# A change to a kernel

A Trainium2 kernel in raw Bass for eight cores. Each change is traced through the code before it is run; then its result is given, and at the end why.

## The inputs

From the reference program:

~~~python
D_MODEL = 1024
BATCH = 16
SEQ = 2048
DEPTH = 1
DEC_BATCH = 16
DEC_SEQ = 64
PAST_LEN = 4096
CHUNK = 64
N_MEM = 256
H_A = 8
DH_A = 64
BAND_CHUNKS = 8
WIN_A = BAND_CHUNKS * CHUNK
REL_CLIP = 128
H_B = 4
DH_B = 64
H_M = 4
DH_M = 128
D_A = H_A * DH_A
D_B = H_B * 2 * DH_B
D_M = H_M * DH_M
N_BRANCH = 3
D_IN = 3 * D_A + 3 * D_B + D_M + N_BRANCH * D_MODEL
D_FF = 2816
CONV_W = 3
Q_BLOCK = 128
EPS = 1e-6
NEG_INF = -1e30
def setup_inputs(seed: int = 0) -> dict:
    key = jax.random.key(seed)
    ks = iter(jax.random.split(key, 40))
    def nrm(shape, scale=1.0):
        return jax.random.normal(next(ks), shape, jnp.float32) * scale
    a_buf = min(WIN_A, PAST_LEN)
    return {
        "x_prompt": nrm((BATCH, SEQ, D_MODEL)),
        "x_sample": nrm((DEC_BATCH, DEC_SEQ, D_MODEL)),
        "mem_prompt": nrm((BATCH, N_MEM, D_MODEL)),
        "cache_a_k": nrm((DEPTH, DEC_BATCH, a_buf, H_A, DH_A)),
        "cache_a_v": nrm((DEPTH, DEC_BATCH, a_buf, H_A, DH_A)),
        "cache_b_k": nrm((DEPTH, DEC_BATCH, PAST_LEN, H_B, 2 * DH_B)),
        "cache_b_v": nrm((DEPTH, DEC_BATCH, PAST_LEN, H_B, 2 * DH_B)),
        "cache_mem_k": nrm((DEPTH, DEC_BATCH, N_MEM, H_M, DH_M)),
        "cache_mem_v": nrm((DEPTH, DEC_BATCH, N_MEM, H_M, DH_M)),
        "state_ffn_conv": nrm((DEPTH, DEC_BATCH, CONV_W - 1, D_FF)),
        "g_mix": 1.0 + nrm((DEPTH, D_MODEL), 0.02),
        "w_in": nrm((DEPTH, D_MODEL, D_IN), D_MODEL ** -0.5),
        "b_gate": nrm((DEPTH, N_BRANCH * D_MODEL), 0.02),
        "rel_bias": nrm((DEPTH, H_A, 2 * REL_CLIP + 1), 0.1),
        "lam_q": nrm((DEPTH, 2, DH_B), 0.1),
        "lam_k": nrm((DEPTH, 2, DH_B), 0.1),
        "g_sub": 1.0 + nrm((DEPTH, 2 * DH_B), 0.02),
        "g_mem": 1.0 + nrm((DEPTH, D_MODEL), 0.02),
        "w_mem_kv": nrm((DEPTH, D_MODEL, 2 * D_M), D_MODEL ** -0.5),
        "w_oa": nrm((DEPTH, D_A, D_MODEL), D_A ** -0.5),
        "w_ob": nrm((DEPTH, D_B, D_MODEL), D_B ** -0.5),
        "w_om": nrm((DEPTH, D_M, D_MODEL), D_M ** -0.5),
        "w_out": nrm((DEPTH, D_MODEL, D_MODEL), D_MODEL ** -0.5),
        "g_ffn": 1.0 + nrm((DEPTH, D_MODEL), 0.02),
        "w_up": nrm((DEPTH, D_MODEL, 2 * D_FF), D_MODEL ** -0.5),
        "w_conv": nrm((DEPTH, CONV_W, D_FF), CONV_W ** -0.5),
        "b_conv": nrm((DEPTH, D_FF), 0.02),
        "w_down": nrm((DEPTH, D_FF, D_MODEL), D_FF ** -0.5),
        "g_final": 1.0 + nrm((D_MODEL,), 0.02),
    }
~~~

## The kernel

This version passes the check below. Parts that the changes do not touch are left out, as marked.

~~~python
import numpy as np
from contextlib import ExitStack
import concourse.bass as bass
import concourse.mybir as mybir
from concourse.bass_utils import run_bass_kernel_spmd
F32 = mybir.dt.float32
BF16 = mybir.dt.bfloat16
AF = mybir.ActivationFunctionType
ALU = mybir.AluOpType
AX = mybir.AxisListType
D = 1024
KD = 8
SEQ = 2048
TS = 512
NSTEP = SEQ // TS
DFF = 2816
NFF = 22
LPAST = 4096
# ... lines 19 to 25 stand in the diff
        self.handle = handle
        self.count = 0
class Values:
# ... lines 29 to 39 left out
    def up(self, name, *events):
        s = self.sema(name)
        s.count += 1
        for ev in events:
            self.events[ev] = (name, s.count)
        return s.handle, 1
    def up_dma(self, name, *events):
        s = self.sema(name)
        s.count += 16
        for ev in events:
            self.events[ev] = (name, s.count)
        return s.handle, 16
# ... lines 52 to 55 left out
    def number(self, kind, key):
        of = self.numbers.setdefault(kind, {})
        of[key] = len(of)
        return of[key]
# ... lines 60 to 68 left out
    def wait_ge(self, *event):
        if self.values.known is None:
            return
        name, value = self.values.known.events[event]
        if self.passed.get(name, 0) < value:
            self.passed[name] = value
            self.e.wait_ge(self.values.sema(name).handle, value)
def build_nc():
    known = None
    for _ in range(2):
# ... lines 79 to 84 left out
def program(nc, es, v):
    pe, act, dve, pool, sp = [Engine(e, v) for e in (nc.tensor, nc.scalar, nc.vector, nc.gpsimd, nc.sync)]
    def din(name, shape):
        return nc.dram_tensor(name, list(shape), F32, kind="ExternalInput").ap()
    def dout(name, shape):
        return nc.dram_tensor(name, list(shape), F32, kind="ExternalOutput").ap()
    def sb(name, shape, dt):
        return es.enter_context(nc.sbuf_tensor("s_" + name, list(shape), dt))
    xp = din("xp", [2, SEQ, D]); xs = din("xs", [2, 64, D]); memp = din("memp", [2, 256, D])
# ... lines 94 to 100 left out
    g4 = din("g4", [4, 128, D])
# ... lines 102 to 119 left out
    biasB0 = sb("biasB0", [128, 2, 16], F32)
    rbfar = sb("rbfar", [128, 8], F32); nrb = sb("nrb", [128, 8], F32)
    bg = sb("bg", [128, 24], F32); wc = sb("wc", [128, NFF, 3], F32); bc = sb("bc", [128, NFF], F32)
    gsubs = sb("gsubs", [128, 1], F32); gsubr = sb("gsubr", [128, 128], F32); nlam = sb("nlam", [128, 1], F32); lams = sb("lams", [128, 2], F32)
# ... lines 124 to 130 stand in the diff
    omT = sb("omT", [128, 4, TS], BF16)
    oaT, obT = U[:, 12:16, :], U[:, 16:20, :]
    ring = sb("ring", [128, NRING, RING_COLS], BF16)
    pT = sb("pT", [128, 4, 2, 512], BF16)
    onorm = sb("onorm", [128, 2, 4, 128], BF16)
    zr = sb("zr", [128, 2, 8], F32); zl = sb("zl", [128, 2, 4], F32); ssb = sb("ssb", [128, 2, 4], F32)
    wk = sb("wk", [128, 6, 512], F32)
    abuf = sb("abuf", [128, 3, 514], F32)
    ahist = sb("ahist", [128, 2, NFF, 2], F32)
    stg = sb("stg", [128, 3, 512], F32)
    xn = sb("xn", [128, 2, D], BF16)
    stat = sb("stat", [128, 64], F32)
# ... lines 143 to 145 left out
    psall = es.enter_context(nc.psum_tensor("ps", [128, 8, 512], F32))
    ps = [psall[:, i, :] for i in range(8)]
    psT = ps[7].bitcast(BF16)
    qaT = lambda c: U[:, c, :]
    qbT = lambda h: U[:, 4 + h, :]
    qmT = lambda h: U[:, 8 + h, :]
    SAMPLE = 8
    prompt = lambda n: n < SAMPLE
# ... lines 154 to 182 stand in the diff
            return [(0, KD, 512, w_cols(w_in, i * 512, 512), 128, 512)]
        if kind == "mg":
            parts = [(512 * j, 4, 128, w_cols(w, i * 128, 128), 128, 128) for j, w in enumerate((w_oa, w_ob, w_om))]
            return parts + [(1536 + bb * 128, KD, 128, w_cols(w_in, 3584 + bb * 1024 + i * 128, 128), 128, 384) for bb in range(3)]
        if kind == "out":
            return [(0, KD, 512, w_cols(w_out, i * 512, 512), 128, 512)]
# ... lines 189 to 197 stand in the diff
        g = v.number("gemm", key)
        if g >= 7:
            pe.wait_ge("free", g - 7)
        return ps[g % 7]
# ... lines 202 to 205 left out
    def bank(key):
        return ps[v.of("gemm", key) % 7]
    def freed(key):
        return ("free", v.of("gemm", key))
# ... lines 210 to 212 left out
        kind, n, i = key[0], key[1], key[2]
# ... lines 214 to 219 left out
        return staged(key) and key[0] in ("tva", "tvb", "tmv")
    def t_norm(kind, n, i, tsz):
        u = norm_no[(kind, n, i)]
        w = v.number("bank7", ("norm", u))
        pe.wait_ge("xn", u)
        if w:
            pe.wait_ge("bank7", w - 1)
        for k in range(KD):
# ... lines 228 to 233 stand in the diff
        if kind in ("mix", "mem"):
            act.wait_ge("xin", kind, n, i)
# ... lines 236 to 245 stand in the diff
        act.wait_ge("lnq", u)
        act.e.activation(out=r, in_=r, func=AF.Exp, scale=-0.5).then_inc(*v.up("a_stat", ("rstd", u)))
    def a_hT(kind, n, i, c0, tsz):
        u = norm_no[(kind, n, i)]
        if by_act(i):
# ... lines 251 to 271 stand in the diff
        if by_act(key[2]):
            act.wait_ge("full", key)
            if s >= 3:
                act.wait_ge("stored", s - 3)
                if v.has("vcopy", s - 3):
                    act.wait_ge("vcopy", s - 3)
            act.e.activation(out=stg[0:tsz, s % 3, 0:ncol], in_=bk[0:tsz, 0:ncol], func=AF.Copy
                             ).then_inc(*v.up("a_stg", ("stg", s), ("ev", key), freed(key)))
        act.wait_ge("stg", s)
        act.e.dma_start(out=dst, in_=stg[0:tsz, s % 3, 0:ncol]).then_inc(*v.up_dma("stored%d" % (s % 3), ("stored", s)))
    def d_stage(key, bk, tsz, ncol):
        s = v.of("stg", key)
        if not by_act(key[2]):
            dve.wait_ge("full", key)
            if s >= 3:
                dve.wait_ge("stored", s - 3)
                if v.has("vcopy", s - 3):
                    dve.wait_ge("vcopy", s - 3)
            dve.e.tensor_copy(out=stg[0:tsz, s % 3, 0:ncol], in_=bk[0:tsz, 0:ncol]
                              ).then_inc(*v.up("d_stg", ("stg", s), ("ev", key), freed(key)))
    def p_copy(key, dst, tsz):
        s = v.of("stg", key)
        pool.wait_ge("stg", s)
        pool.e.tensor_copy(out=dst, in_=stg[0:tsz, s % 3, :].rearrange("p (h d) -> p h d", h=dst.shape[1])).then_inc(*v.up("p_vcopy", ("vcopy", s), ("vrow", key)))
    def t_fm(key, wv, c0, K, rhs, ncols, kpart=128):
        bk = begin(key)
        for k in range(K):
            m = pe.e.matmul(bk[:, 0:ncols], lhsT=wv[0:kpart, k, c0:c0 + 128], rhs=rhs(k), start=(k == 0), stop=(k == K - 1))
        m.then_inc(*v.up("pe_gemm", ("full", key)))
    def t_tm(key, lhs, tsz, wv, ncol, K, waits=None):
        bk = begin(key)
        for k in range(K):
            if waits is not None:
                pe.wait_ge(*waits(k))
            m = pe.e.matmul(bk[0:tsz, 0:ncol], lhsT=lhs(k), rhs=wv[:, k, 0:ncol], start=(k == 0), stop=(k == K - 1))
        m.then_inc(*v.up("pe_gemm", ("full", key)))
    def t_slot(n, key):
# ... lines 309 to 381 stand in the diff
        if kind == "kb":
            return kbT[:, c, (n % 4) * TS:(n % 4 + 1) * TS] if prompt(n) else kbT[:, c, 0:128]
        return U[:, {"qa": 0, "qb": 4, "qm": 8}[kind] + c, 0:ntok(n)]
# ... lines 385 to 388 left out
        if kind in ("tka", "tva"):
# ... lines 390 to 393 left out
        for kind, g in PROJ:
# ... lines 395 to 398 left out
    def t_proj(n):
        t_wait_hT("mix", n)
        for kind, g, fm, tm in proj_parts(n):
            t_slot(n, ("in", g))
            wv = wview(n, ("in", g), 0, KD, 512)
# ... lines 404 to 414 left out
        for kind, g, fm, tm in proj_parts(n):
# ... lines 416 to 430 left out
        for kind, g, fm, tm in proj_parts(n):
# ... lines 432 to 447 left out
        for kind in ("va", "vb"):
# ... lines 449 to 489 left out
    def t_qk(n, its, i):
        kind, h, kt, j, q0, q1, u, first, last = its[i]
        s = 2 * (i % 2)
        if i >= 2:
            pe.wait_ge("exp", n, i - 2)
# ... lines 495 to 501 stand in the diff
            for x in range(2):
                r = slice(64 * x, 64 * x + 64)
                kT = kaT[r, h, (kt % 8) * 128:(kt % 8) * 128 + 128] if kind == "A" else kbT[r, h, kt * 128:(kt + 1) * 128]
                m = pe.e.matmul(ps[s + x][:, q0:q1], lhsT=kT, rhs=U[r, h + (0 if kind == "A" else 4), q0:q1], start=True, stop=True)
        m.then_inc(*v.up("pe_qk", ("qk", n, i)))
    def t_pv(n, its, i, opened):
        kind, h, kt, j, q0, q1, u, first, last = its[i]
        w = v.number("pT", (n, i))
        if first:
            for b in range(O_BANKS[kind]):
                g = v.number("obank", (n, u, b))
                if g >= 3:
                    pe.wait_ge("ofree", g - 3)
        pe.wait_ge("p", n, i)
# ... lines 516 to 522 stand in the diff
                                start=fresh, stop=last, skip_group_check=True)
        m.then_inc(*v.up("pe_pv", ("pv", n, i), ("pfree", w), *([("o", n, u)] if last else [])))
# ... lines 525 to 531 left out
    def t_attn(n):
        its = items(n)
        all_free()
        for kind in ("ka", "kb"):
            for c in range(4):
                pe.wait_ge("ev", (kind, n, c))
        for kind in ("tva", "tvb"):
# ... lines 539 to 553 left out
    def a_exp(n, its, i):
        kind, h, kt, j, q0, q1, u, first, last = its[i]
# ... lines 556 to 569 left out
        c0, bias = (max(q0, 256), biasB0[:, 1, o:o + 1]) if h == 0 else (q0, biasB[:, h, o:o + 1])
# ... lines 571 to 584 left out
    def d_mask(n, its, i):
        kind, h, kt, j, q0, q1, u, first, last = its[i]
# ... lines 587 to 598 left out
        kind, h = UNITS[u]
# ... lines 600 to 664 left out
    def p_attn(n):
        its = items(n)
        for i, (kind, h, kt, j, q0, q1, u, first, last) in enumerate(its):
            if kind == "A" and j < 3:
                cc = 64 * (2 * j + 1)
# ... lines 670 to 686 left out
    def t_qk_m(its, i, tag, qc):
        kind, h, m, mt, q0, q1, u, first, last = its[i]
# ... lines 689 to 692 left out
    def t_pv_m(its, i, tag):
        kind, h, m, mt, q0, q1, u, first, last = its[i]
# ... lines 695 to 759 left out
        bb, kind, j = x
# ... lines 761 to 769 left out
    def a_kT(x):
        if by_act(k_no[x]):
            k_ready(act, x)
            dst, src = k_dst(x)
            act.e.activation(out=dst, in_=src, func=AF.Copy
                             ).then_inc(*v.up("a_kT", ("kT", k_no[x]), ("bank7", v.of("bank7", ("k", x)))))
    def d_kT(x):
        if not by_act(k_no[x]):
            k_ready(dve, x)
            dst, src = k_dst(x)
            dve.e.tensor_copy(out=dst, in_=src).then_inc(*v.up("d_kT", ("kT", k_no[x]), ("bank7", v.of("bank7", ("k", x)))))
    def p_kin(x):
        bb, kind, j = x
        q = k_no[x]
        src = {"A": cak, "B": cbk, "M": cmk}[kind][bb, j * 128:(j + 1) * 128, :]
# ... lines 785 to 795 left out
        src = {"A": cav, "B": cbv}[kind][bb, j * 128:(j + 1) * 128, :]
# ... lines 797 to 799 left out
    def t_sA(bb):
# ... lines 801 to 812 left out
        for j in range(5):
            last, nk = j == 4, 64 if j == 4 else 128
# ... lines 815 to 836 left out
            for h in range(8):
                vv = va[0:64, bb, h, 0:64] if last else vtile[:, v_no[x] % 2, h * 64:(h + 1) * 64]
# ... lines 839 to 841 left out
            pe.e.matmul(ps[1][:, 0:512], lhsT=ones[0:nk, :], rhs=pS(w)[0:nk, 0:512], start=(j == 0), stop=last,
                        skip_group_check=True
# ... lines 844 to 883 left out
    def t_sB(bb):
        qc = bb * 64
        def qk(kt):
            last, nk = kt == 32, 64 if kt == 32 else 128
# ... lines 888 to 904 left out
        def pv(kt):
            last, nk = kt == 32, 64 if kt == 32 else 128
# ... lines 907 to 913 left out
            for h in range(4):
                for m in range(2):
                    g = m * 4 + h
                    vv = vb[0:64, bb, h, 0:128] if last else vtile[:, v_no[x] % 2, h * 128:(h + 1) * 128]
                    pe.e.matmul(ps[0][:, g * 64:(g + 1) * 64], lhsT=vv, rhs=pS(w)[0:nk, g * 64:(g + 1) * 64],
                                start=(kt == 0 and g == 0), stop=last, skip_group_check=True)
            pe.e.matmul(ps[1][:, 0:512], lhsT=ones[0:nk, :], rhs=pS(w)[0:nk, 0:512], start=(kt == 0), stop=last,
                        skip_group_check=True
                        ).then_inc(*v.up("pe_pv", ("pfree", w), ("soz", "B", bb, kt), *([] if last else [("vuse", v_no[x])])))
        qk(0)
        for kt in range(33):
# ... lines 925 to 931 left out
        for kt in range(33):
# ... lines 933 to 954 left out
        for kt in range(33):
# ... lines 956 to 1005 left out
    def t_merge(n):
# ... lines 1007 to 1009 left out
        for f in range(8):
# ... lines 1011 to 1015 left out
            elif f == 0:
                for bb in range(2):
                    pe.wait_ge("dout", ("sb", bb), 3)
# ... lines 1019 to 1025 left out
        so = [wview(n, ("out", cg), 0, KD, 512) for cg in range(2)]
        for cg in range(2):
            t_slot(n, ("out", cg))
# ... lines 1029 to 1034 stand in the diff
        c = ntok(n)
        for f in range(8):
            for bb in range(3):
                key = ("gt", n, f, bb)
                act.wait_ge("full", key)
# ... lines 1040 to 1045 left out
                act.e.activation(out=wk[:, (f % 2) * 3 + bb, 0:c], in_=bank(key)[:, 0:c], func=AF.Sigmoid,
                                 bias=bg[:, bb * 8 + f:bb * 8 + f + 1]).then_inc(*v.up("a_gate", ("gate", n, f, bb), freed(key)))
    def d_merge(n):
        c = ntok(n)
        for f in range(8):
            for bb, kind in enumerate(("oa", "ob", "om")):
# ... lines 1052 to 1054 left out
                dve.wait_ge("full", key)
                dve.e.tensor_tensor(out=g, in0=bank(key)[:, 0:c], in1=g, op=ALU.mult).then_inc(*v.up("d_gate", ("gmul", n, f, bb), freed(key)))
        for i, (c0, tsz) in enumerate(tiles(n)):
# ... lines 1058 to 1063 stand in the diff
    def p_merge(n):
        c = ntok(n)
        p_cast(24)
        for f in range(8):
            g = [wk[:, (f % 2) * 3 + bb, 0:c] for bb in range(3)]
            pool.wait_ge("gmul", n, f, 1)
            pool.e.tensor_tensor(out=g[0], in0=g[0], in1=g[1], op=ALU.add).then_inc(*v.up("p_m", ("m01", n, f)))
            pool.wait_ge("gmul", n, f, 2)
            pool.wait_ge("m01", n, f)
# ... lines 1073 to 1090 stand in the diff
                v.number("stg", key)
                bk = begin(key)
                pe.wait_ge("hist", n, NFF - 1, hb)
# ... lines 1094 to 1106 stand in the diff
            a_hT("ffn", n, i, c0, tsz)
        for c in range(NFF):
            key, s = ("ua", n, c), c % 3
            act.wait_ge("full", key)
            if c >= 3:
                act.wait_ge("conv", n, c - 3)
                act.wait_ge("hist", n, c - 3, segs(n)[-1][2])
            elif n:
                act.wait_ge("conv", n - 1, NFF - 3 + (c - (NFF % 3)) % 3)
                act.wait_ge("hist", n - 1, NFF - 1, segs(n - 1)[-1][2])
            for q0, m, hb in segs(n):
                a0 = q0 + 2 * hb + 2
                x = act.e.activation(out=abuf[:, s, a0:a0 + m], in_=bank(key)[:, q0:q0 + m], func=AF.Copy)
            x.then_inc(*v.up("a_up", ("a", n, c), freed(key)))
# ... lines 1121 to 1126 stand in the diff
                s = v.of("stg", key)
                act.wait_ge("full", key)
                act.wait_ge("stored", s - 3)
                if v.has("vcopy", s - 3):
                    act.wait_ge("vcopy", s - 3)
                act.e.activation(out=stg[0:NFF, s % 3, 0:256], in_=bank(key)[0:NFF, 0:256], func=AF.Copy
                                 ).then_inc(*v.up("a_stg", ("stg", s), freed(key)))
                act.wait_ge("stg", s)
                dst = (pconv[n // 4] if prompt(n) else sconv[hb]).rearrange("j (c p) -> c j p", p=128)
                act.e.dma_start(out=dst, in_=stg[0:NFF, s % 3, 0:256].rearrange("c (j p) -> c j p", j=2)
# ... lines 1137 to 1142 stand in the diff
            dve.wait_ge("a", n, c)
            dve.wait_ge("head", n, c)
            if c < 3:
                dve.wait_ge("m", n, 7)
            for q0, m, hb in segs(n):
                a0 = q0 + 2 * hb
                r = wk[:, 3 + c % 3, q0:q0 + m]
                dve.e.tensor_scalar(out=r, in0=abuf[:, s, a0 + 2:a0 + 2 + m], scalar1=wc[:, c, 2:3], scalar2=bc[:, c:c + 1],
                                    op0=ALU.mult, op1=ALU.add).then_inc(*v.up("d_conv", ("conv0", n, c, hb)))
                dve.wait_ge("conv0", n, c, hb)
                dve.e.scalar_tensor_tensor(out=r, in0=abuf[:, s, a0 + 1:a0 + 1 + m], scalar=wc[:, c, 1:2], in1=r,
                                           op0=ALU.mult, op1=ALU.add).then_inc(*v.up("d_conv", ("conv1", n, c, hb)))
                dve.wait_ge("conv1", n, c, hb)
                dve.e.scalar_tensor_tensor(out=r, in0=abuf[:, s, a0:a0 + m], scalar=wc[:, c, 0:1], in1=r,
                                           op0=ALU.mult, op1=ALU.add).then_inc(*v.up("d_conv", ("conv", n, c)))
            key = ("ug", n, c)
            dve.wait_ge("gelu", n, c)
# ... lines 1160 to 1174 stand in the diff
                pool.wait_ge("conv", n, c - 3)
            elif n:
                pool.wait_ge("conv", n - 1, NFF - 3 + (c - (NFF % 3)) % 3)
# ... lines 1178 to 1188 left out
    def a_fin(n):
        for i, (c0, tsz) in enumerate(tiles(n)):
            a_stats("fin", n, i, tsz)
            act.wait_ge("yfin", n, i)
            dst = y_p[n // 4, (n % 4) * TS + c0:(n % 4) * TS + c0 + tsz, :] if prompt(n) else y_s[i, :, :]
            act.e.dma_start(out=dst, in_=xt[0:tsz, i, :]).then_inc(*v.up_dma("stored_y%d" % i, ("stored_y", n, i)))
    def d_fin(n):
# ... lines 1196 to 1209 stand in the diff
            p_cast.done += 1
            if idx >= 4:
                pool.wait_ge("cast", idx - 4)
            for c0, K, ncol, src, np_, cs in slot_parts(slot_keys[idx]):
                dst = wscr[idx, 0:np_, c0:c0 + K * cs].rearrange("p (k c) -> p k c", k=K)[:, :, 0:ncol]
                pool.e.dma_start(out=dst, in_=src).then_inc(*v.up_dma("cast%d" % (idx % 4), ("cast", idx)))
    p_cast.done = 0
    def s_setup():
        for name, dst, src in (("identf", identf, ident_d[:, :]), ("rbfar", rbfar, rbfar_d[:, :]), ("bg", bg, bgT[:, :]),
# ... lines 1219 to 1223 left out
            sp.e.dma_start(out=out, in_=src).then_inc(*v.up_dma("const", ("const",), ("gain", "mem", 0)))
        for h in range(8):
            if h >= 4:
                sp.wait_ge("strip", h - 4)
            sp.e.dma_start(out=wk[:, 2 + h % 4, :], in_=relT_d[:, h, 0:512]).then_inc(*v.up_dma("rel%d" % (h % 4), ("rel", h)))
            sp.e.dma_start(out=abuf[:, 0, (h % 4) * 128:(h % 4) * 128 + 128], in_=relT_d[:, h, 512:640]
                           ).then_inc(*v.up_dma("rel%d" % (h % 4), ("rel", h)))
        sp.e.dma_start(out=gb[:, 0, :], in_=g4[0, :, :]).then_inc(*v.up_dma("gain0", ("gain", "mix", 0)))
        sp.e.dma_start(out=gb[:, 1, :], in_=g4[2, :, :]).then_inc(*v.up_dma("gain1", ("gain", "ffn", 0)))
# ... lines 1233 to 1239 left out
    def d_setup():
# ... lines 1241 to 1267 left out
        dve.e.tensor_scalar(out=nlam[:], in0=nlam[:], scalar1=-LAM_INIT, scalar2=None, op0=ALU.add).then_inc(*v.up("d_set", ("setup_d",)))
# ... lines 1269 to 1282 left out
    def tensor_program():
        pe.wait_ge("ident")
        pe.wait_ge("const")
# ... lines 1286 to 1295 stand in the diff
            else:
                for bb in range(2):
                    t_sA(bb)
                    t_sB(bb)
                    t_sM(bb)
            t_merge(n)
            t_ffn(n)
# ... lines 1303 to 1313 stand in the diff
            else:
                for bb in range(2):
                    a_sA(bb)
                    a_sB(bb)
                    a_sM(bb)
            a_merge(n)
            a_ffn(n)
            a_fin(n)
# ... lines 1322 to 1331 stand in the diff
            else:
                for bb in range(2):
                    d_sA(bb)
# ... lines 1335 to 1339 left out
    def gpsimd_program():
        p_setup()
        for n in range(9):
            if prompt(n) and n % 4 == 0:
                if n:
# ... lines 1345 to 1351 stand in the diff
            else:
                p_sample()
            p_merge(n)
            p_ffn(n)
            p_fin(n)
    def sync_program():
        s_setup()
        for w, (n, key) in enumerate(loads):
            if w >= NRING:
                sp.wait_ge("slot", w - NRING)
# ... lines 1362 to 1367 stand in the diff
                    sp.e.dma_start(out=sa_v[i, 0:448, :], in_=cav[i, 64:512, :]).then_inc(*v.up_dma("stored_c", ("stored_c",)))
            if (n, key) == (8, ("in", 1)):
                sp.wait_ge("full", ("cs", 7, 0))
                sp.e.dma_start(out=ahist[:, :, :, :], in_=sconvT[:, :, :, :]).then_inc(*v.up_dma("hist_in", ("hist_in",)))
        for s in range(3):
            sp.wait_ge("stored", max(x for x in range(v.count("stg")) if x % 3 == s))
        for i in range(4):
            sp.wait_ge("stored_y", 8 if i < 2 else 7, i)
        sp.wait_ge("stored_c")
# ... lines 1377 to 1382 left out
def kernel(x_prompt, x_sample, mem_prompt, cache_a_k, cache_a_v, cache_b_k, cache_b_v,
# ... lines 1384 to 1390 left out
    g4 = f(np.stack([np.tile(np.asarray(g).reshape(1, D), (128, 1)) for g in (g_mix[0], g_mem[0], g_ffn[0], g_final)]))
# ... lines 1392 to 1415 left out
        m.update(xp=f(x_prompt[sl]), xs=f(x_sample[sl]), memp=f(mem_prompt[sl]),
                 cak=f(np.asarray(cache_a_k[0, sl]).reshape(2, 512, 512)), cav=f(np.asarray(cache_a_v[0, sl]).reshape(2, 512, 512)),
                 cbk=f(np.asarray(cache_b_k[0, sl]).reshape(2, LPAST, 512)), cbv=f(np.asarray(cache_b_v[0, sl]).reshape(2, LPAST, 512)),
                 cmk=f(np.asarray(cache_mem_k[0, sl]).reshape(2, 256, 512)), cmv=f(np.asarray(cache_mem_v[0, sl]).reshape(2, 256, 512)),
                 sconvT=f(np.asarray(state_ffn_conv[0, sl]).reshape(2, 2, NFF, 128).transpose(3, 0, 2, 1)))
# ... lines 1421 to 1434 left out
~~~

## The check

Each version is built for the chip and then run in the instruction-level simulator with its race detector on. The run must end, and the outputs must be finite and agree with the reference within bounds. A version can fail by a data race, a semaphore race, a deadlock, NaN or inf, wrong values, a read of memory that it has not written, or a refusal by the build. The simulator fills memory that was never written with NaN and refuses most reads of bytes that still belong to an earlier tile. The race detector takes semaphore waits and drains, with what follows from them, as order. Queue order serves between TensorE's matmuls and transposes, except in the row-tile case below; on another engine it does not order a compute instruction's write after an earlier compute instruction's read, whatever the distance. It also counts as data races, when nothing orders them, two engines on one PSUM bank and 32-partition quadrant, reads included; two matmuls from different row tiles of one tiling mode into one bank and quadrant; and two Pool instructions in which different Q7 cores both read or both write the same 16 partitions, the cores being counted from each operand's start partition. A wait on an engine's compute instruction covers its earlier compute instructions. Most reads of SBUF or PSUM bytes last written under another tensor's name are refused, padding included.

## Change 1, to the kernel above

~~~diff
--- before.py
+++ after.py
@@ -19,7 +19,7 @@
 EPS = 1e-6
 LAM_INIT = 0.2
 NRING = 3
-RING_COLS = 5632
+RING_COLS = 4608
 SLOPES = [2.0 ** (-8.0 * (h + 1) / 4.0) for h in range(4)]
 class Signal:
     def __init__(self, handle):
@@ -124,7 +124,7 @@
     gb = sb("gb", [128, 3, D], F32)
     kbT = sb("kbT", [128, 4, SEQ], BF16); vb = sb("vb", [128, 16, 4, 130], BF16)
     kaT = sb("kaT", [128, 4, 1024], BF16); va = sb("va", [128, 8, 8, 66], BF16)
-    mkT = sb("mkT", [128, 4, 256], BF16); mv = sb("mv", [128, 2, 4, 130], BF16)
+    mkT = sb("mkT", [128, 4, 512], BF16); mv = sb("mv", [128, 4, 4, 130], BF16)
     xt = sb("xt", [128, 4, D], F32)
     hT = sb("hT", [128, KD, TS], BF16)
     U = sb("U", [128, NFF, TS], BF16)
@@ -154,29 +154,29 @@
     ntok = lambda n: TS if prompt(n) else 128
     tiles = lambda n: [(i * 128, 128) for i in range(4)] if prompt(n) else [(0, 64), (64, 64)]
     last_t = lambda n: prompt(n) and n % 4 == 3
-    norms = []
-    loads = []
+    DN_K = ((0, 8), (8, 16), (16, 22))
+    norms = [("mem", 0, i) for i in range(4)] + [("mix", 0, i) for i in range(4)]
+    loads = [(("mem", 0), ("mem", 0)), (("mem", 0), ("mem", 1))]
     PROJ = (("ka", 1), ("kb", 4), ("va", 2), ("vb", 5), ("qa", 0), ("qb", 3), ("qm", 6))
     for n in range(9):
-        if n % 4 == 0 and prompt(n):
-            norms += [("mem", n // 4, i) for i in range(2)]
-            loads += [(("mem", n // 4), ("mem", 0)), (("mem", n // 4), ("mem", 1))]
-        for kind in ("mix", "ffn", "fin"):
-            norms += [(kind, n, i) for i in range(len(tiles(n)))]
+        norms += [("ffn", n, i) for i in range(len(tiles(n)))]
+        if n < SAMPLE:
+            norms += [("mix", n + 1, i) for i in range(len(tiles(n + 1)))]
+        norms += [("fin", n, i) for i in range(len(tiles(n)))]
         loads += [(n, ("in", g)) for _, g in PROJ] + [(n, ("mg", f)) for f in range(8)]
         loads += [(n, ("out", g)) for g in range(2)] + [(n, ("up", c)) for c in range(NFF // 2)]
-        loads += [(n, ("dn", g)) for g in range(4)]
+        loads += [(n, ("dn", cg, part)) for cg in range(2) for part in range(3)]
     norm_no = {key: u for u, key in enumerate(norms)}
     load_no = {key: w for w, key in enumerate(loads)}
-    slot_keys = [key for _, key in loads[:34]]
+    slot_keys = [key for _, key in loads[:36]]
     slot_no = {key: i for i, key in enumerate(slot_keys)}
     tr_before = lambda u: [w for w in range(u - 2, -1, -2) if norms[w][0] != "fin"][:1]
-    wscr = nc.dram_tensor("wscr", [len(slot_keys), 128, RING_COLS], BF16, kind="Internal").ap()
+    wscr = nc.dram_tensor("wscr", [len(slot_keys), 128, RING_COLS + 256], BF16, kind="Internal").ap()
     def w_cols(W, c0, ncol):
         return W.rearrange("(k p) c -> p k c", p=128)[:, :, c0:c0 + ncol]
     w_down_v = w_down.rearrange("(k p) c -> p k c", p=128)
     def slot_parts(key):
-        kind, i = key
+        kind, i = key[:2]
         if kind == "mem":
             return [(0, KD, 512, w_cols(w_mem, i * 512, 512), 128, 512)]
         if kind == "in":
@@ -189,9 +189,12 @@
         if kind == "up":
             return [(0, KD, 256, w_cols(w_up, i * 256, 256), 128, 256),
                     (2048, KD, 256, w_cols(w_up, DFF + i * 256, 256), 128, 256)]
-        return [(0, NFF, 256, w_down_v[:, :, i * 256:(i + 1) * 256], 128, 256)]
+        k0, k1 = DN_K[key[2]]
+        return [(0, k1 - k0, 512, w_down_v[:, k0:k1, i * 512:(i + 1) * 512], 128, 512)]
     def slot_cols(key):
-        return {"mem": 4096, "in": 4096, "mg": 4608, "out": 4096, "up": 4096, "dn": 5632}[key[0]]
+        if key[0] == "dn":
+            return 512 * (DN_K[key[2]][1] - DN_K[key[2]][0])
+        return {"mem": 4096, "in": 4096, "mg": 4608, "out": 4096, "up": 4096}[key[0]]
     def wview(n, key, c0, K, ncol):
         return ring[:, load_no[(n, key)] % NRING, c0:c0 + K * ncol].rearrange("p (k c) -> p k c", k=K)
     def begin(key):
@@ -228,6 +231,25 @@
             m = pe.e.transpose(out=psT[:, k * 128:k * 128 + tsz], in_=xn[0:tsz, u % 2, k * 128:(k + 1) * 128],
                                identity=ident[0:tsz, 0:tsz])
         m.then_inc(*v.up("pe_tr", ("tr", u)))
+    ahead = [(n, i) for n in range(1, 9) for i in range(len(tiles(n)))]
+    ahead_no = {key: k for k, key in enumerate(ahead)}
+    def x_rows(kind, n, i):
+        if kind == "mix" and n:
+            s = ahead_no[(n, i)] % 3
+            return wk[:, 2 * s:2 * s + 2, :].rearrange("p a c -> p (a c)")
+        return xt[:, i, :]
+    def s_ahead(n, i):
+        k = ahead_no[(n, i)]
+        if k >= 3:
+            pn, pi = ahead[k - 3]
+            sp.wait_ge("xn", norm_no[("mix", pn, pi)])
+        for f in (6, 7):
+            sp.wait_ge("m", n - 1, f)
+        if k % 3:
+            sp.wait_ge("ffn", n - 1, NFF - 1)
+        c0, tsz = tiles(n)[i]
+        src = xp[n // 4, (n % 4) * TS + c0:(n % 4) * TS + c0 + tsz, :] if prompt(n) else xs[i, :, :]
+        sp.e.dma_start(out=x_rows("mix", n, i)[0:tsz, :], in_=src).then_inc(*v.up_dma("ahead%d" % (k % 3), ("xin", "mix", n, i)))
     def a_stats(kind, n, i, tsz):
         u = norm_no[(kind, n, i)]
         r = stat[0:tsz, u % 32:u % 32 + 1]
@@ -236,10 +258,10 @@
         elif kind == "ffn":
             act.wait_ge("res1", n, i, 1)
         else:
-            act.wait_ge("res2", n, i, 3)
+            act.wait_ge("res2", n, i, 1)
         for w in tr_before(u):
             act.wait_ge("tr", w)
-        act.e.activation(out=xn[0:tsz, u % 2, :], in_=xt[0:tsz, i, :], func=AF.Square, scale=1.0 / 32.0,
+        act.e.activation(out=xn[0:tsz, u % 2, :], in_=x_rows(kind, n, i)[0:tsz, :], func=AF.Square, scale=1.0 / 32.0,
                          accum_out=r).then_inc(*v.up("a_stat", ("ssq", u)))
         act.wait_ge("ssq", u)
         act.e.activation(out=r, in_=r, func=AF.Ln, bias=EPS, scale=1.0).then_inc(*v.up("a_stat", ("lnq", u)))
@@ -251,21 +273,23 @@
             act.wait_ge("tr", u)
             act.e.activation(out=hT[:, :, c0:c0 + tsz], in_=psT.rearrange("p (k c) -> p k c", k=KD)[:, :, 0:tsz],
                              func=AF.Copy).then_inc(*v.up("a_hT", ("hT", u), ("bank7", v.of("bank7", ("norm", u)))))
-    def d_hT(kind, n, i, c0, tsz):
+    def d_xn(kind, n, i, tsz):
         u = norm_no[(kind, n, i)]
         dve.wait_ge("rstd", u)
-        dve.wait_ge("gain", kind, n if kind == "mem" else n // 4 if kind == "fin" else 0)
+        dve.wait_ge("gain", kind, 0)
         g = {"mix": 0, "ffn": 1, "mem": 2}[kind]
         for w in tr_before(u):
             dve.wait_ge("tr", w)
-        dve.e.scalar_tensor_tensor(out=xn[0:tsz, u % 2, :], in0=xt[0:tsz, i, :], scalar=stat[0:tsz, u % 32:u % 32 + 1],
+        dve.e.scalar_tensor_tensor(out=xn[0:tsz, u % 2, :], in0=x_rows(kind, n, i)[0:tsz, :], scalar=stat[0:tsz, u % 32:u % 32 + 1],
                                    in1=gb[0:tsz, g, :], op0=ALU.mult, op1=ALU.mult).then_inc(*v.up("d_xn", ("xn", u)))
+    def d_hT(kind, n, i, c0, tsz):
+        u = norm_no[(kind, n, i)]
         if not by_act(i):
             dve.wait_ge("tr", u)
             dve.e.tensor_copy(out=hT[:, :, c0:c0 + tsz], in_=psT.rearrange("p (k c) -> p k c", k=KD)[:, :, 0:tsz]
                               ).then_inc(*v.up("d_hT", ("hT", u), ("bank7", v.of("bank7", ("norm", u)))))
     def t_wait_hT(kind, n):
-        for i in range(2 if kind == "mem" else len(tiles(n))):
+        for i in range(4 if kind == "mem" else len(tiles(n))):
             pe.wait_ge("hT", norm_no[(kind, n, i)])
     def a_stage(key, bk, tsz, ncol, dst):
         s = v.of("stg", key)
@@ -309,73 +333,65 @@
         pe.wait_ge("ring", load_no[(n, key)])
     def t_slot_done(n, key):
         v.also("pe_gemm", ("slot", load_no[(n, key)]))
-    def t_mem(b):
-        for i in range(2):
-            t_norm("mem", b, i, 128)
-        t_wait_hT("mem", b)
-        t_slot(("mem", b), ("mem", 0))
-        wv = wview(("mem", b), ("mem", 0), 0, KD, 512)
+    def t_mem():
+        for i in range(4):
+            t_norm("mem", 0, i, 128)
+        t_wait_hT("mem", 0)
+        t_slot(("mem", 0), ("mem", 0))
+        wv = wview(("mem", 0), ("mem", 0), 0, KD, 512)
         for c in range(4):
-            t_fm(("mk", b, c), wv, c * 128, KD, lambda k: hT[:, k, 0:256], 256)
-        for i in range(2):
-            v.number("stg", ("tmk", b, i))
-            t_tm(("tmk", b, i), lambda k: hT[:, k, i * 128:(i + 1) * 128], 128, wv, 512, KD)
-        t_slot_done(("mem", b), ("mem", 0))
-        t_slot(("mem", b), ("mem", 1))
-        wv = wview(("mem", b), ("mem", 1), 0, KD, 512)
-        for i in range(2):
-            v.number("stg", ("tmv", b, i))
-            t_tm(("tmv", b, i), lambda k: hT[:, k, i * 128:(i + 1) * 128], 128, wv, 512, KD)
-        t_slot_done(("mem", b), ("mem", 1))
-    def a_mem(b):
-        for i in range(2):
-            a_stats("mem", b, i, 128)
-            a_hT("mem", b, i, i * 128, 128)
+            t_fm(("mk", 0, c), wv, c * 128, KD, lambda k: hT[:, k, :], 512)
+        for i in range(4):
+            v.number("stg", ("tmk", 0, i))
+            t_tm(("tmk", 0, i), lambda k: hT[:, k, i * 128:(i + 1) * 128], 128, wv, 512, KD)
+        t_slot_done(("mem", 0), ("mem", 0))
+        t_slot(("mem", 0), ("mem", 1))
+        wv = wview(("mem", 0), ("mem", 1), 0, KD, 512)
+        for i in range(4):
+            v.number("stg", ("tmv", 0, i))
+            t_tm(("tmv", 0, i), lambda k: hT[:, k, i * 128:(i + 1) * 128], 128, wv, 512, KD)
+        t_slot_done(("mem", 0), ("mem", 1))
+    def a_mem():
+        for i in range(4):
+            a_stats("mem", 0, i, 128)
+            a_hT("mem", 0, i, i * 128, 128)
         for c in (0, 2):
-            act.wait_ge("full", ("mk", b, c))
-            act.e.activation(out=mkT[:, c, :], in_=bank(("mk", b, c))[:, 0:256], func=AF.Copy
-                             ).then_inc(*v.up("a_ev", ("ev", ("mk", b, c)), freed(("mk", b, c))))
+            act.wait_ge("full", ("mk", 0, c))
+            act.e.activation(out=mkT[:, c, :], in_=bank(("mk", 0, c))[:, :], func=AF.Copy
+                             ).then_inc(*v.up("a_ev", ("ev", ("mk", 0, c)), freed(("mk", 0, c))))
         for kind, out in (("tmk", pm_k), ("tmv", pm_v)):
-            for i in range(2):
-                a_stage((kind, b, i), bank((kind, b, i)), 128, 512, out[b, i * 128:(i + 1) * 128, :])
-    def d_mem(b):
-        for i in range(2):
-            d_hT("mem", b, i, i * 128, 128)
+            for i in range(4):
+                a_stage((kind, 0, i), bank((kind, 0, i)), 128, 512, out[i // 2, (i % 2) * 128:(i % 2 + 1) * 128, :])
+    def d_mem():
+        for i in range(4):
+            d_xn("mem", 0, i, 128)
+            d_hT("mem", 0, i, i * 128, 128)
         for c in (1, 3):
-            dve.wait_ge("full", ("mk", b, c))
-            dve.e.tensor_copy(out=mkT[:, c, :], in_=bank(("mk", b, c))[:, 0:256]
-                              ).then_inc(*v.up("d_ev", ("ev", ("mk", b, c)), freed(("mk", b, c))))
+            dve.wait_ge("full", ("mk", 0, c))
+            dve.e.tensor_copy(out=mkT[:, c, :], in_=bank(("mk", 0, c))[:, :]
+                              ).then_inc(*v.up("d_ev", ("ev", ("mk", 0, c)), freed(("mk", 0, c))))
         for kind in ("tmk", "tmv"):
-            for i in range(2):
-                d_stage((kind, b, i), bank((kind, b, i)), 128, 512)
-    def p_mem(b):
-        if b:
-            pool.wait_ge("yfin", 3, 3)
-            pool.e.dma_start(out=gb[:, 2, :], in_=g4[1, :, :]).then_inc(*v.up_dma("gain2", ("gain", "mem", b)))
-        for i in range(2):
-            if b:
-                pool.wait_ge("stored_y", 3, i)
-            pool.e.dma_start(out=xt[:, i, :], in_=memp[b, i * 128:(i + 1) * 128, :]
-                             ).then_inc(*v.up_dma("xin%d" % i, ("xin", "mem", b, i)))
+            for i in range(4):
+                d_stage((kind, 0, i), bank((kind, 0, i)), 128, 512)
+    def p_mem():
+        for i in range(4):
+            pool.e.dma_start(out=xt[:, i, :], in_=memp[i // 2, (i % 2) * 128:(i % 2 + 1) * 128, :]
+                             ).then_inc(*v.up_dma("xin%d" % i, ("xin", "mem", 0, i)))
         p_cast(7)
-        pool.wait_ge("xn", norm_no[("mem", b, 1)])
-        pool.e.dma_start(out=gb[:, 2, :], in_=g4[3, :, :]).then_inc(*v.up_dma("gain2", ("gain", "fin", b)))
-        if b == 0:
-            for i in range(4):
-                p_load_x(0, i)
-        else:
-            for i in range(4):
-                p_load_x(4, i)
-        for i in range(2):
-            p_copy(("tmv", b, i), mv[:, i, :, 0:128], 128)
+        pool.wait_ge("xn", norm_no[("mem", 0, 3)])
+        pool.e.dma_start(out=gb[:, 2, :], in_=g4[3, :, :]).then_inc(*v.up_dma("gain2", ("gain", "fin", 0)))
+        for i in range(4):
+            p_load_x(0, i)
+        for i in range(4):
+            p_copy(("tmv", 0, i), mv[:, i, :, 0:128], 128)
     def p_load_x(n, i):
         c0, tsz = tiles(n)[i]
         src = xp[n // 4, (n % 4) * TS + c0:(n % 4) * TS + c0 + tsz, :] if prompt(n) else xs[i, :, :]
-        if n % 4 == 0 and prompt(n) and i < 2:
-            pool.wait_ge("xn", norm_no[("mem", n // 4, i)])
-        elif n:
+        if n == 0:
+            pool.wait_ge("xn", norm_no[("mem", 0, i)])
+        else:
             pool.wait_ge("stored_y", n - 1, i)
-        pool.e.dma_start(out=xt[0:tsz, i, :], in_=src).then_inc(*v.up_dma("xin%d" % i, ("xin", "mix", n, i)))
+        pool.e.dma_start(out=xt[0:tsz, i, :], in_=src).then_inc(*v.up_dma("xin%d" % i, ("xres", n, i), *([("xin", "mix", 0, i)] if n == 0 else [])))
     def fm_dst(kind, n, c):
         if kind == "ka":
             return kaT[:, c, (n % 2) * TS:(n % 2) * TS + TS] if prompt(n) else kaT[:, c, 0:128]
@@ -495,7 +511,7 @@
         if kind == "M":
             pe.wait_ge("ev", ("qm", n, h))
             for x in range(2):
-                m = pe.e.matmul(ps[s + x][:, 0:TS], lhsT=mkT[:, h, x * 128:(x + 1) * 128], rhs=U[:, 8 + h, :], start=True, stop=True)
+                m = pe.e.matmul(ps[s + x][:, 0:TS], lhsT=mkT[:, h, (2 * (n // 4) + x) * 128:(2 * (n // 4) + x + 1) * 128], rhs=U[:, 8 + h, :], start=True, stop=True)
         else:
             if first:
                 pe.wait_ge("ev", ("qa" if kind == "A" else "qb", n, h))
@@ -516,7 +532,7 @@
         for x in range(2):
             for qt in range(q0 // 128, q1 // 128):
                 b, c0 = o_block(kind, qt, x)
-                vv = {"A": lambda: va[:, kt % 8, 2 * h + x, 0:65], "B": lambda: vb[:, kt, h, 0:129], "M": lambda: mv[:, x, h, 0:129]}[kind]()
+                vv = {"A": lambda: va[:, kt % 8, 2 * h + x, 0:65], "B": lambda: vb[:, kt, h, 0:129], "M": lambda: mv[:, 2 * (n // 4) + x, h, 0:129]}[kind]()
                 fresh = (u, b) not in opened
                 opened.add((u, b))
                 m = pe.e.matmul(o_bank(n, u, b)[:, c0:c0 + vv.shape[1]], lhsT=pT[:, w % 4, x, qt * 128:(qt + 1) * 128], rhs=vv,
@@ -1029,6 +1045,8 @@
         for i, (c0, tsz) in enumerate(tiles(n)):
             for cg in range(2):
                 t_tm(("out", n, i, cg), lambda k: U[:, k, c0:c0 + tsz], tsz, so[cg], 512, KD, waits=lambda k: ("m", n, k))
+            if i >= 2:
+                t_norm("ffn", n, i - 2, tsz)
         for cg in range(2):
             t_slot_done(n, ("out", cg))
     def a_merge(n):
@@ -1058,6 +1076,7 @@
             for cg in range(2):
                 key = ("out", n, i, cg)
                 r = xt[0:tsz, i, cg * 512:(cg + 1) * 512]
+                dve.wait_ge("xres", n, i)
                 dve.wait_ge("full", key)
                 dve.e.tensor_tensor(out=r, in0=bank(key)[0:tsz, 0:512], in1=r, op=ALU.add
                                     ).then_inc(*v.up("d_res", ("res1", n, i, cg), freed(key)))
@@ -1073,18 +1092,38 @@
             pool.e.tensor_tensor(out=U[:, f, 0:c], in0=g[0], in1=g[2], op=ALU.add).then_inc(*v.up("p_m", ("m", n, f)))
     def segs(n):
         return [(0, TS, 0)] if prompt(n) else [(0, 64, 0), (64, 64, 1)]
+    def t_up(n, keys, c0, c1):
+        for kind, cc in keys:
+            key = (kind, n, cc)
+            t_slot(n, ("up", cc // 2))
+            if c0 == 0:
+                begin(key)
+            wv = wview(n, ("up", cc // 2), 0 if kind == "ua" else 2048, KD, 256)
+            for k in range(KD):
+                m = pe.e.matmul(bank(key)[:, c0:c1], lhsT=wv[:, k, (cc % 2) * 128:(cc % 2 + 1) * 128], rhs=hT[:, k, c0:c1],
+                                start=(k == 0), stop=(k == KD - 1), skip_group_check=True)
+            if c1 == ntok(n):
+                m.then_inc(*v.up("pe_gemm", ("full", key)))
+                if kind == "ug" and cc % 2:
+                    t_slot_done(n, ("up", cc // 2))
     def t_ffn(n):
         c = ntok(n)
-        for i, (c0, tsz) in enumerate(tiles(n)):
-            t_norm("ffn", n, i, tsz)
-        t_wait_hT("ffn", n)
-        for cp in range(NFF // 2):
-            key = ("up", cp)
-            t_slot(n, key)
-            for cc in range(2):
-                t_fm(("ua", n, cp * 2 + cc), wview(n, key, 0, KD, 256), cc * 128, KD, lambda k: hT[:, k, 0:c], c)
-                t_fm(("ug", n, cp * 2 + cc), wview(n, key, 2048, KD, 256), cc * 128, KD, lambda k: hT[:, k, 0:c], c)
-            t_slot_done(n, key)
+        groups = [(kind, cc) for cc in range(NFF) for kind in ("ua", "ug")]
+        if prompt(n):
+            for i in range(2):
+                pe.wait_ge("hT", norm_no[("ffn", n, i)])
+            t_up(n, groups[0:3], 0, 256)
+            t_norm("ffn", n, 2, 128)
+            t_up(n, groups[3:6], 0, 256)
+            t_norm("ffn", n, 3, 128)
+            t_wait_hT("ffn", n)
+            t_up(n, groups[0:6], 256, 512)
+            t_up(n, groups[6:], 0, 512)
+        else:
+            for i in range(2):
+                t_norm("ffn", n, i, 64)
+            t_wait_hT("ffn", n)
+            t_up(n, groups, 0, c)
         if last_t(n) or not prompt(n):
             for _, _, hb in segs(n):
                 key = ("cs", n, hb)
@@ -1094,13 +1133,26 @@
                 for j in range(2):
                     m = pe.e.transpose(out=bk[0:NFF, j * 128:(j + 1) * 128], in_=ahist[:, hb, :, j], identity=identf[:, :])
                 m.then_inc(*v.up("pe_gemm", ("full", key)))
-        for cg in range(4):
-            key = ("dn", cg)
-            t_slot(n, key)
-            for i, (c0, tsz) in enumerate(tiles(n)):
-                t_tm(("dn", n, cg, i), lambda k: U[:, k, c0:c0 + tsz], tsz, wview(n, key, 0, NFF, 256), 256, NFF,
-                     waits=lambda k: ("ffn", n, k))
-            t_slot_done(n, key)
+        nxt = tiles(n + 1) if n < SAMPLE else []
+        for cg in range(2):
+            for part, (k0, k1) in enumerate(DN_K):
+                t_slot(n, ("dn", cg, part))
+                wv = wview(n, ("dn", cg, part), 0, k1 - k0, 512)
+                for i, (c0, tsz) in enumerate(tiles(n)):
+                    key = ("dn", n, cg, i)
+                    if part == 0:
+                        begin(key)
+                    for k in range(k0, k1):
+                        pe.wait_ge("ffn", n, k)
+                        m = pe.e.matmul(bank(key)[0:tsz, :], lhsT=U[:, k, c0:c0 + tsz], rhs=wv[:, k - k0, :], start=(k == 0), stop=(k == NFF - 1))
+                    if part == 2:
+                        m.then_inc(*v.up("pe_gemm", ("full", key)))
+                if part < 2:
+                    m.then_inc(*v.up("pe_gemm", ("dn_part", n, cg, part)))
+                t_slot_done(n, ("dn", cg, part))
+                i = 3 * cg + part - 1
+                if 0 <= i < len(nxt):
+                    t_norm("mix", n + 1, i, nxt[i][1])
     def a_ffn(n):
         for i, (c0, tsz) in enumerate(tiles(n)):
             a_stats("ffn", n, i, tsz)
@@ -1121,6 +1173,13 @@
             act.wait_ge("conv", n, c)
             r = wk[:, 3 + c % 3, 0:ntok(n)]
             act.e.activation(out=r, in_=r, func=AF.Gelu_apprx_tanh).then_inc(*v.up("a_gelu", ("gelu", n, c)))
+        nxt = tiles(n + 1) if n < SAMPLE else []
+        for i, (c0, tsz) in enumerate(nxt):
+            a_stats("mix", n + 1, i, tsz)
+            if i:
+                a_hT("mix", n + 1, i - 1, *nxt[i - 1])
+        if nxt:
+            a_hT("mix", n + 1, len(nxt) - 1, *nxt[-1])
         if last_t(n) or not prompt(n):
             for _, _, hb in segs(n):
                 key = ("cs", n, hb)
@@ -1137,6 +1196,7 @@
                                 ).then_inc(*v.up_dma("stored%d" % (s % 3), ("stored", s)))
     def d_ffn(n):
         for i, (c0, tsz) in enumerate(tiles(n)):
+            d_xn("ffn", n, i, tsz)
             d_hT("ffn", n, i, c0, tsz)
         for c in range(NFF):
             s = c % 3
@@ -1160,15 +1220,29 @@
             dve.wait_ge("full", key)
             dve.e.tensor_tensor(out=U[:, c, 0:ntok(n)], in0=bank(key)[:, 0:ntok(n)], in1=wk[:, 3 + c % 3, 0:ntok(n)], op=ALU.mult
                                 ).then_inc(*v.up("d_ffn", ("ffn", n, c), freed(key)))
-        for cg in range(4):
+        nxt = tiles(n + 1) if n < SAMPLE else []
+        def res2(cg):
             for i, (c0, tsz) in enumerate(tiles(n)):
                 key = ("dn", n, cg, i)
-                r = xt[0:tsz, i, cg * 256:(cg + 1) * 256]
+                r = xt[0:tsz, i, cg * 512:(cg + 1) * 512]
                 dve.wait_ge("full", key)
-                dve.e.tensor_tensor(out=r, in0=bank(key)[0:tsz, 0:256], in1=r, op=ALU.add
+                dve.e.tensor_tensor(out=r, in0=bank(key)[0:tsz, 0:512], in1=r, op=ALU.add
                                     ).then_inc(*v.up("d_res", ("res2", n, i, cg), freed(key)))
+        for i in range(min(2, len(nxt))):
+            d_xn("mix", n + 1, i, nxt[i][1])
+        if nxt:
+            d_hT("mix", n + 1, 0, *nxt[0])
+            if len(nxt) > 2:
+                d_xn("mix", n + 1, 2, nxt[2][1])
+            d_hT("mix", n + 1, 1, *nxt[1])
+        res2(0)
+        for i in range(2, len(nxt)):
+            if i > 2:
+                d_xn("mix", n + 1, i, nxt[i][1])
+            d_hT("mix", n + 1, i, *nxt[i])
+        res2(1)
     def p_ffn(n):
-        p_cast(33)
+        p_cast(35)
         for c in range(NFF):
             s = c % 3
             if c >= 3:
@@ -1196,14 +1270,13 @@
         for i, (c0, tsz) in enumerate(tiles(n)):
             u = norm_no[("fin", n, i)]
             dve.wait_ge("rstd", u)
-            dve.wait_ge("gain", "fin", min(n // 4, 1))
+            dve.wait_ge("gain", "fin", 0)
             dve.e.scalar_tensor_tensor(out=xt[0:tsz, i, :], in0=xt[0:tsz, i, :], scalar=stat[0:tsz, u % 32:u % 32 + 1],
                                        in1=gb[0:tsz, 2, :], op0=ALU.mult, op1=ALU.mult).then_inc(*v.up("d_fin", ("yfin", n, i)))
     def p_fin(n):
-        if n % 4 != 3 or n == 7:
-            if n < 8:
-                for i in range(len(tiles(n + 1))):
-                    p_load_x(n + 1, i)
+        if n < 8:
+            for i in range(len(tiles(n + 1))):
+                p_load_x(n + 1, i)
     def p_cast(upto):
         while p_cast.done < min(upto + 1, len(slot_keys)):
             idx = p_cast.done
@@ -1286,10 +1359,10 @@
         pe.wait_ge("setup_d")
         pe.wait_ge("setup_p")
         for n in range(9):
-            if prompt(n) and n % 4 == 0:
-                t_mem(n // 4)
-            for i, (c0, tsz) in enumerate(tiles(n)):
-                t_norm("mix", n, i, tsz)
+            if n == 0:
+                t_mem()
+                for i in range(4):
+                    t_norm("mix", n, i, 128)
             t_proj(n)
             if prompt(n):
                 t_attn(n)
@@ -1303,11 +1376,11 @@
     def scalar_program():
         a_setup()
         for n in range(9):
-            if prompt(n) and n % 4 == 0:
-                a_mem(n // 4)
-            for i, (c0, tsz) in enumerate(tiles(n)):
-                a_stats("mix", n, i, tsz)
-                a_hT("mix", n, i, c0, tsz)
+            if n == 0:
+                a_mem()
+                for i, (c0, tsz) in enumerate(tiles(n)):
+                    a_stats("mix", n, i, tsz)
+                    a_hT("mix", n, i, c0, tsz)
             a_proj(n)
             if prompt(n):
                 a_attn(n)
@@ -1322,10 +1395,11 @@
     def vector_program():
         d_setup()
         for n in range(9):
-            if prompt(n) and n % 4 == 0:
-                d_mem(n // 4)
-            for i, (c0, tsz) in enumerate(tiles(n)):
-                d_hT("mix", n, i, c0, tsz)
+            if n == 0:
+                d_mem()
+                for i, (c0, tsz) in enumerate(tiles(n)):
+                    d_xn("mix", n, i, tsz)
+                    d_hT("mix", n, i, c0, tsz)
             d_proj(n)
             if prompt(n):
                 d_attn(n)
@@ -1345,7 +1419,8 @@
                     pool.wait_ge("full", ("cs", 3, 0))
                     pool.e.memset(ahist[:, 0, :, :], 0.0).then_inc(*v.up("p_set", ("hist0",)))
                     pool.wait_ge("hist0")
-                p_mem(n // 4)
+                else:
+                    p_mem()
             p_proj(n)
             if prompt(n):
                 p_attn(n)
@@ -1362,6 +1437,15 @@
             idx, c = slot_no[key], slot_cols(key)
             sp.wait_ge("cast", idx)
             sp.e.dma_start(out=ring[:, w % NRING, 0:c], in_=wscr[idx, :, 0:c]).then_inc(*v.up_dma("ring%d" % (w % NRING), ("ring", w)))
+            if n != ("mem", 0) and n < SAMPLE:
+                nxt = len(tiles(n + 1))
+                if key == ("up", 4) and ahead_no[(n + 1, 0)] % 3 == 0:
+                    s_ahead(n + 1, 0)
+                if key == ("dn", 0, 2):
+                    for i in range(1 if ahead_no[(n + 1, 0)] % 3 == 0 else 0, min(3, nxt)):
+                        s_ahead(n + 1, i)
+                if key == ("dn", 1, 0) and nxt > 3:
+                    s_ahead(n + 1, 3)
             if (n, key) == (8, ("in", 5)):
                 for i in range(2):
                     sp.e.dma_start(out=sa_k[i, 0:448, :], in_=cak[i, 64:512, :]).then_inc(*v.up_dma("stored_c", ("stored_c",)))
~~~

### Trace

1. Hunks in order.
- `RING_COLS` 5632 to 4608. `mkT` and `mv` double in size.
- `norms`, `loads`, `slot_keys` (34 to 36), `wscr` width, `slot_parts` and `slot_cols`: "dn" becomes 2 column groups by 3 K parts.
- New `x_rows` and `s_ahead`: next-step x goes to `wk` pairs, semaphores "ahead0..2".
- `a_stats`: fin waits `("res2", n, i, 1)` and the Square reads `x_rows`.
- `d_hT` is split into `d_xn` (writes `xn`) and `d_hT` (evacuates bank 7).
- `t_mem`, `a_mem`, `d_mem`, `p_mem`: both batch rows at once, 4 tiles. `p_load_x` signals "xres".
- M attention indexes `mkT` and `mv` by `n // 4`.
- `t_merge`: `t_norm("ffn", n, i - 2, tsz)` inside the out-projection loop. `d_merge`: a wait on "xres".
- `t_up`, `t_ffn`, `a_ffn`, `d_ffn`: split up-projection, accumulation of dn in 3 parts, norms of step n+1 inside step n.
- `p_fin`, the engine programs and `sync_program`: loads and calls moved to match.

2. Space. `ring` loses 3 x 1024 x 2 = 6144 bytes per partition. `mkT` gains 4 x 256 x 2 = 2048 and `mv` gains 2 x 4 x 130 x 2 = 2080. Net use falls by 2016 bytes.
The widest ring load is "mg" at 1536 + 3 x 8 x 128 = 4608, equal to `RING_COLS`. A dn part is 8 x 512 = 4096 or 6 x 512 = 3072. Everything fits.

3. Slot count. One step has 7 + 8 + 2 + 11 + 6 = 34 loads, plus 2 "mem" loads makes 36, the slice length. `p_cast(35)` reaches index 35. No key is left without a cast.

4. Mem phase, 4 tiles. Norm numbers 0..3 are mem and 4..7 are mix 0. For u=2, `tr_before` gives 0; ACT and DVE both wait for `tr` 0 before rewriting `xn[0]`. PE takes the norms in the order 0, 1, 2, 3, while ACT and DVE do statistics and evacuation in that same order, so nothing there waits for a later PE instruction.
Gemm numbers: mk 0..3, tmk 4..7, tmv 8..11. tmk tile 3 (g=7) waits free 0, from ACT's mk c=0 evacuation, whose matmuls are already issued. tmv tile 3 (g=11) waits free 4, from the staging of tmk tile 0. Both sources are ahead of the waiters.
Staging: stg 3 waits stored 0 and stg 7 waits vcopy 4. Pool reaches `p_copy` after `p_load_x`, whose n=0 branch waits only `xn` of mem. That chain ends.

5. x loads for n=0. `pool.wait_ge("xn", norm_no[("mem", 0, i)])` precedes the DMA into `xt[:, i, :]`. The `xn` instruction itself waited for `rstd`, which follows the ACT Square read of the same rows. The previous readers are covered. The DMA signals both `xres` and `xin`, so `a_stats("mix", 0, i)` and `d_merge(0)` have their events.

6. Out projection of step 0, PE side. After the change the loop in `t_merge` reads:
`for cg in range(2): t_tm(("out", n, i, cg), ...)` and then `if i >= 2: t_norm("ffn", n, i - 2, tsz)`.
For a prompt step there are 4 tiles. The PE order is: out(0,0), out(0,1), out(1,0), out(1,1), out(2,0), out(2,1), norm ffn 0, out(3,0), out(3,1), norm ffn 1.
`t_norm` starts with `pe.wait_ge("xn", u)`, with u = 8 for `("ffn", 0, 0)`. Question: who produces `xn` 8, and does that producer need anything from out(3, *)?

7. DVE side. `("xn", u)` is raised only in `d_xn`. Its callers, a name new in this diff, are `d_mem`, the n == 0 mix loop of `vector_program`, and `d_ffn`. The ffn kind occurs only in `d_ffn`:
`for i, ...: d_xn("ffn", n, i, tsz); d_hT("ffn", n, i, c0, tsz)`.
The unchanged structure of `d_merge` is `for i, (c0, tsz) in enumerate(tiles(n)):` with an inner loop over `cg` that does `dve.wait_ge("full", key)` and the `res1` add. The diff's hunk there ends with that `.then_inc`, immediately followed by `def p_merge`. No `d_xn` is inside.
So the DVE order is: res1(0,0), res1(0,1), ... res1(2,1), res1(3,0), res1(3,1), then d_xn ffn 0.

8. Does an elided line call `d_ffn` before `d_merge`? Lines 1335 to 1339 of `vector_program` are not printed, but `d_ffn` consumes "head", `conv` inputs and "full" of the `ug` gemms, all downstream of the merge. Its leading `d_xn("ffn", ...)` also waits `rstd`, and `a_stats("ffn", ...)` waits `("res1", n, i, 1)`, which `d_merge` raises. Calling it first would block too, so either order leaves the cycle.

9. Can the wait on `xn` 8 be skipped? `wait_ge` omits an instruction only when `self.passed` already holds the value. "xn" events count on "d_xn": mem gives 1..4, mix 0 gives 5..8, ffn 0 of step 0 gives 9. PE has passed at most 8, so the wait for 9 is emitted.

10. Close the loop with values. PE sits at d_xn >= 9. Out(3,0) is behind that wait in the PE stream, so the `pe_gemm` value for `("out", 0, 3, 0)` is not raised; the last raised value belongs to out(2,1). DVE performs res1 through tile 2 and stops at `dve.wait_ge("full", ("out", 0, 3, 0))`, with d_xn at 8. ACT can finish statistics for ffn tile 0, since `res1(0,0,1)` is done, but raising `rstd` does not move DVE. The Trainium skill's page on TensorE lets only LDWEIGHTS be pulled ahead of in-flight matmuls, with MATMULs in program order, so out(3,0) cannot overtake; the VectorE queue is strict FIFO. PE waits for DVE and DVE for PE.
The sample step has two tiles, so `i >= 2` is never true there; the cycle belongs to every prompt step and is met at n = 0.

11. Remaining places, briefly. In `t_ffn` the norms 2 and 3 would be served by `d_ffn` in order, without the same crossing. `s_ahead` waits "m" 6 and 7 for slot 0, and additionally the last "ffn" for slots 1 and 2, whose `wk` columns 2..5 are used by the gelu work; this matches the buffers. `t_up` begins gemm numbers at c0 == 0 only, six open banks out of seven. These are all later than the stop.

12. Weighing. The stop in steps 6 to 10 is certain on every schedule, occurs in the first prompt step, and precedes all of the step-ahead code. The mem phase before it traces without an unordered access in the printed lines. The forecast is a deadlock between PE, at the `xn` wait of ffn tile 0, and DVE, at the "full" wait of out tile 3.

Verdict before the run: it deadlocks (chance of passing: 2 in 100).

### Result

The version deadlocked.

~~~text
DeadlockException: Deadlock detected!
simulate(): machine quiescent with 5 timeline(s) still parked — deadlock:
  Core 0: PE waits for DVE, DVE waits for PE.
  Core 0: PE is stuck at I-1360 (EventSemaphore, just before kernel.py:231): m_d_xn (Sem104) is 8 and must be >= 9. DVE I-27648 (TensorScalarPtr, kernel.py:283) would add 1, but comes 6 instructions after I-27642, where DVE is stuck; 63 more instructions would add to it.
  Core 0: DVE is stuck at I-27642 (EventSemaphore, just before kernel.py:1081): m_pe_gemm (Sem109) is 98 and must be >= 99. PE I-1377 (Matmult, kernel.py:330) would add 1, but comes 17 instructions after I-1360, where PE is stuck; 1209 more instructions would add to it.
  Core 0: PL is stuck at I-33551 (EventSemaphore, just before kernel.py:1262): m_a_up (Sem129) is 0 and must be >= 1. ACT I-21828 (Activation, kernel.py:1171) would add 1, but comes 23 instructions after I-21805, where ACT is stuck; 197 more instructions would add to it.
  Core 0: ACT is stuck at I-21805 (EventSemaphore, just before kernel.py:274): m_pe_tr (Sem105) is 8 and must be >= 9. PE I-1368 (Matmult, kernel.py:231) would add 1, but comes 8 instructions after I-1360, where PE is stuck; 63 more instructions would add to it.
  Core 0: SP is stuck at I-35638 (EventSemaphore, just before kernel.py:1439): m_pe_gemm (Sem109) is 98 and must be >= 100. PE I-1377 (Matmult, kernel.py:330) would add 1, but comes 17 instructions after I-1360, where PE is stuck; 1209 more instructions would add to it.
~~~

## Trying a fix

Steps 6 to 10 found this loop: `m_d_xn` stays 8 below 9, `m_pe_gemm` 98 below 99. `d_merge` must supply `d_xn` for the two ffn tiles that `t_merge` transposes. The printed order holds a like loop at n = 3: dn(1,2) needs the cs bank, freed only after ACT's next-step norms.

~~~diff
--- before.py
+++ after.py
@@ -1081,4 +1081,6 @@
                 dve.e.tensor_tensor(out=r, in0=bank(key)[0:tsz, 0:512], in1=r, op=ALU.add
                                     ).then_inc(*v.up("d_res", ("res1", n, i, cg), freed(key)))
+            if i >= 2:
+                d_xn("ffn", n, i - 2, 128)
     def p_merge(n):
         c = ntok(n)
@@ -1174,11 +1176,4 @@
             r = wk[:, 3 + c % 3, 0:ntok(n)]
             act.e.activation(out=r, in_=r, func=AF.Gelu_apprx_tanh).then_inc(*v.up("a_gelu", ("gelu", n, c)))
-        nxt = tiles(n + 1) if n < SAMPLE else []
-        for i, (c0, tsz) in enumerate(nxt):
-            a_stats("mix", n + 1, i, tsz)
-            if i:
-                a_hT("mix", n + 1, i - 1, *nxt[i - 1])
-        if nxt:
-            a_hT("mix", n + 1, len(nxt) - 1, *nxt[-1])
         if last_t(n) or not prompt(n):
             for _, _, hb in segs(n):
@@ -1195,7 +1190,15 @@
                 act.e.dma_start(out=dst, in_=stg[0:NFF, s % 3, 0:256].rearrange("c (j p) -> c j p", j=2)
                                 ).then_inc(*v.up_dma("stored%d" % (s % 3), ("stored", s)))
+        nxt = tiles(n + 1) if n < SAMPLE else []
+        for i, (c0, tsz) in enumerate(nxt):
+            a_stats("mix", n + 1, i, tsz)
+            if i:
+                a_hT("mix", n + 1, i - 1, *nxt[i - 1])
+        if nxt:
+            a_hT("mix", n + 1, len(nxt) - 1, *nxt[-1])
     def d_ffn(n):
         for i, (c0, tsz) in enumerate(tiles(n)):
-            d_xn("ffn", n, i, tsz)
+            if i >= 2 or not prompt(n):
+                d_xn("ffn", n, i, tsz)
             d_hT("ffn", n, i, c0, tsz)
         for c in range(NFF):
~~~

DVE now raises `xn` for ffn tile 0 after res1 of tile 2 and for tile 1 after res1 of tile 3, matching PE. `rstd` for tile 1 needs only the tile 0 transpose, already issued. At n = 3 ACT frees the cs bank before its next-step norms, so dn(1,2) can begin. No space or event count changes. The remaining risk is the step-ahead use of `wk` against left-out lines, never yet run; a pass is likelier than not. Chance of passing: 73 in 100.

The patched version passed the check.

The run confirms the forecast: the patched version passed, but was not run on a chip. The patch cures the printed cycle and keeps the change. Its cs hunk was never tested alone. PE's transpose of ffn tile 0 now waits until DVE has done `res1` of tile 2. `d_xn` for that tile could stand after `res1` of tile 1. At n = 3 and 7 the next step's norms wait behind cs staging.

## Why change 1 failed

A wait moved ahead of matmuls is safe only if its producer does not wait for those matmuls. Before the change no PE wait for an ffn `xn` stood among the out matmuls: `t_norm` of kind "ffn" opened `t_ffn`, as its DVE half opened `d_ffn`. The rule comes from the code and the skill pages: MATMULs stay in program order and the VectorE queue is strict FIFO, so a chip would hang too.

The same rule covers the order in which banks are freed. Gemm g+7 waits for gemm g, so whoever frees g must not first wait for PE work that stands behind that wait. The cs bank met this before the change because ACT staged cs directly after the gelu loop. This second cycle was read from the code and rests on `by_act`, which is left out; no run showed it.

The trace in hindsight. The forecast was right, by the true cause. Steps 6, 7, 9 and 10 decided it.

Step 11 is false at "`wk` columns 2..5 are used by the gelu work": the gelu rows are `wk[:, 3 + c % 3`, so 3 to 5; 2 to 5 is what `s_ahead` slots 1 and 2 fill.

It also missed a likely second cycle at n = 3, which no run reached: with cs as gemm g, dn group 1 tile 2 is g+7 and waits for cs to be freed, while ACT stages cs only after `a_hT` of mix norms 2 and 3, which PE issues later. That assumes `by_act`, left out, picks one of them. The patched version stages cs first.

Step 8 rests on left-out lines.

To carry over. When a change moves a PE instruction with its wait earlier among matmuls, check that the producing instruction on the other engine stands ahead of that engine's own waits on the matmuls now behind it. Check likewise that whoever frees a PSUM bank does not first wait for PE work that stands behind the wait for that bank's next use.
